# A change to a kernel

A Trainium2 kernel in Tile for eight cores. Each change is traced through the code before it is run; then its result is given, and at the end why.

## The inputs

From the reference program:

~~~python
D_MODEL = 1024
BATCH = 1
SEQ = 512
DEPTH = 2
N_EVEN = (DEPTH + 1) // 2
N_ODD = DEPTH // 2
A_HEADS = 8
A_HEAD_DIM = 64
IDX_HEADS = 4
IDX_DIM = 64
TOPK_MAX = 256
Q_BLOCK = 128
B_HEADS = 4
B_DK = 64
B_DV = 128
GLA_RANK = 16
GLA_TAU = 16.0
GLA_CHUNK = 64
C_WIDTH = D_MODEL
CONV_WIDTH = 31
REL_BUCKETS = 32
REL_MAX_EXACT = 16
REL_MAX_DIST = 128
EPS = 1e-6
A_W = A_HEADS * A_HEAD_DIM
B_KW = B_HEADS * B_DK
B_VW = B_HEADS * B_DV
EVEN_SPLIT = [A_W, A_W, A_W, A_W,
              IDX_HEADS * IDX_DIM, IDX_DIM, IDX_HEADS,
              B_KW, B_KW, B_VW, B_VW, GLA_RANK]
EVEN_COLS = int(sum(EVEN_SPLIT))
ODD_SPLIT = [C_WIDTH, C_WIDTH, C_WIDTH]
ODD_COLS = int(sum(ODD_SPLIT))
MIX_W = A_W + B_VW
kernel_name = "hybrid_dsa_gla_conformer_block"
_drawn_inputs = setup_float32
def setup_float32(seed: int = 0) -> dict:
    key = jax.random.key(0)
    ks = jax.random.split(key, 20)
    f32 = jnp.float32
    nrm = lambda k, shape, s: jax.random.normal(k, shape, f32) * s
    return {
        "x": nrm(ks[0], (BATCH, SEQ, D_MODEL), 1.0),
        "rel_bias": nrm(ks[1], (REL_BUCKETS, A_HEADS), 0.5),
        "norm_even": 1.0 + nrm(ks[2], (N_EVEN, D_MODEL), 0.02),
        "w_in_even": nrm(ks[3], (N_EVEN, D_MODEL, EVEN_COLS), D_MODEL ** -0.5),
        "w_gla_lr": nrm(ks[4], (N_EVEN, GLA_RANK, B_KW), GLA_RANK ** -0.5),
        "b_gla_lr": nrm(ks[5], (N_EVEN, B_KW), 0.1),
        "gla_norm": 1.0 + nrm(ks[6], (N_EVEN, B_DV), 0.02),
        "w_out_even": nrm(ks[7], (N_EVEN, MIX_W, D_MODEL), MIX_W ** -0.5),
        "norm_odd": 1.0 + nrm(ks[8], (N_ODD, D_MODEL), 0.02),
        "w_in_odd": nrm(ks[9], (N_ODD, D_MODEL, ODD_COLS), D_MODEL ** -0.5),
        "conv_w": nrm(ks[10], (N_ODD, CONV_WIDTH, C_WIDTH), CONV_WIDTH ** -0.5),
        "conv_b": nrm(ks[11], (N_ODD, C_WIDTH), 0.02),
        "conv_ln_g": 1.0 + nrm(ks[12], (N_ODD, C_WIDTH), 0.02),
        "conv_ln_b": nrm(ks[13], (N_ODD, C_WIDTH), 0.02),
        "w_out_odd": nrm(ks[14], (N_ODD, C_WIDTH, D_MODEL), C_WIDTH ** -0.5),
        "norm_f": 1.0 + nrm(ks[15], (D_MODEL,), 0.02),
    }
def setup_float32(seed=0):
    import zlib
    import numpy as np
    out = dict(_drawn_inputs(seed))
    spreads = {}
    factors = {'norm_even': 2.949,
     'b_gla_lr': 2.97,
     'gla_norm': 6.568,
     'norm_odd': 6.336,
     'conv_b': 4.409,
     'conv_ln_g': 7.643,
     'conv_ln_b': 8.0,
     'norm_f': 2.864}
    for name, (base, spread) in spreads.items():
        noise = np.random.default_rng([zlib.crc32(name.encode()), seed]).standard_normal(out[name].shape)
        drawn = base * np.exp(spread * noise) if base else spread * noise
        out[name] = __import__('jax').numpy.asarray(drawn.astype(out[name].dtype))
    for name, factor in factors.items():
        out[name] = (out[name] * factor).astype(out[name].dtype)
    return out
def setup_inputs():
    return {k: jnp.asarray(v).astype(jnp.bfloat16) for k, v in setup_float32(0).items()}
~~~

## The kernel

This version passes the check below.

~~~python
import math
from contextlib import ExitStack
import numpy as np
import ml_dtypes
from concourse import mybir
import concourse.bass as bass
BF = mybir.dt.bfloat16
F32 = mybir.dt.float32
I16 = mybir.dt.int16
AF = mybir.ActivationFunctionType
OP = mybir.AluOpType
AX = mybir.AxisListType
ALL = ("core_a", "core_b", "hbm")
GRP = [list(range(8))]
EPS = 1e-6
NEG = -30000.0
def input_shard_spec():
    return {
        "x": (None, ALL, None),
        "conv_w": (None, None, ALL),
        "conv_b": (None, ALL),
    }
def _bucket(d):
    if d < 16:
        return d
    v = np.float32(np.log(np.float32(d) / np.float32(16))) / np.float32(math.log(8.0)) * np.float32(16)
    return min(16 + int(np.float32(v)), 31)
def _consts():
    cb = np.zeros((128, 448), np.float32)
    i2 = np.concatenate([np.eye(64), np.eye(64)], 1)
    cb[:64, 0:128] = i2
    cb[64:, 128:256] = i2
    for j in range(2):
        cb[64 * j : 64 * j + 64, 256:320] = np.arange(64)[:, None] <= np.arange(64)[None, :]
        cb[64 * j : 64 * j + 64, 320 + 64 * j : 384 + 64 * j] = np.eye(64)[::-1]
    oh = np.zeros((33, 1024), np.float32)
    for u in range(1024):
        d = 511 - u
        oh[32 if d < 0 else _bucket(d), u] = 1.0
    tab = np.zeros((8, 16), np.float32)
    for c in range(8):
        tab[c, :8] = np.arange(8) < c
        tab[c, 8] = 64 * c
        tab[c, 9] = 64 * c - 320
    b16 = lambda a: a.astype(ml_dtypes.bfloat16)
    return b16(cb), b16(oh), tab
def kernel(tc, ins, outs):
    nc = tc.nc
    V, S, G, T = nc.vector, nc.scalar, nc.gpsimd, nc.tensor
    out = outs[0]
    cb_np, oh_np, tab_np = _consts()
    cb_d = nc.inline_tensor(cb_np, name="kc_bf")
    oh_d = nc.inline_tensor(oh_np, name="kc_oh")
    tab_d = nc.inline_tensor(tab_np, name="kc_tab")
    rdram = nc.dram_tensor("relbias_tab", [8, 1024], BF)
    ET = mybir.EngineType
    def gated(inst, dep):
        tc.add_manual_dep(inst.ins, dep.name, mybir.DependencyInfo(mybir.DependencyClass.Sync, mybir.DependencyReason.DATA), reason="queue order")
    with tc.sbuf_pool(name="sb", bufs=1) as P, tc.sbuf_pool(name="sw", bufs=4) as PW, tc.psum_pool(name="psl", bufs=4) as PL, tc.psum_pool(
        name="psa", bufs=4
    ) as PA, tc.manual_schedule(engines={ET.PE, ET.SP, ET.Activation, ET.DVE, ET.Pool}), ExitStack() as es:
        TAGS = {"junk0": "jk", "junk1": "jk", "junk2": "jk"}
        for a, b in (
            ("xg", "thg"),
            ("xh", "tht"),
            ("rl0", "dc"),
            ("rl1", "dg_"),
            ("bias", "nn"),
            ("cp", "sc"),
            ("oh", "x1"),
            ("rsb", "pay"),
            ("xl", "hn1"),
            ("az", "ln"),
            ("ez", "thl"),
            ("lz", "sl_"),
            ("nz", "xf"),
        ):
            TAGS[a] = TAGS[b] = "sh_" + a
        def st(shape, dt, name):
            if name in ("wk", "wv", "wq", "wqk", "wvb", "wga"):
                return PW.tile(shape, dt, name=name, tag="w8")
            return P.tile(shape, dt, name=name, tag=TAGS.get(name, name))
        def ps(shape, name, dt=F32):
            return PA.tile(shape, dt, name=name, tag="ps")
        def psl(shape, name, dt=F32):
            return PL.tile(shape, dt, name=name, tag="psl")
        kiA = st([64, 8, 64], F32, "kiA")
        kTA = st([128, 8, 256], BF, "kTA")
        vA = st([128, 4, 512], BF, "vA")
        kvA = st([128, 8, 260], BF, "kvA")
        h1A = st([128, 8, 512], BF, "h1A")
        rec = st([128, 8, 128], BF, "rec")
        yA = st([128, 8, 512], BF, "yA")
        RX = dict(kiA=kiA, kTA=kTA, vA=vA, kvA=kvA, h1A=h1A, rec=rec, yA=yA)
        cc = es.enter_context(tc.collective(replica_groups=GRP, shared_outs=[t[:] for t in RX.values()], sems=len(RX)))
        SEM = dict(zip(RX, cc.sems))
        mhalf = st([128, 1], F32, "mhalf")
        V.memset(mhalf[:], -0.5)
        warm = st([128, 1], F32, "warm")
        S.activation(warm[:], mhalf[:], AF.Exp)
        x2 = st([128, 512], BF, "x2")
        nc.sync.dma_start(out=x2[0:64, :], in_=ins["x"][0, :, 0:512])
        S.dma_start(out=x2[64:128, :], in_=ins["x"][0, :, 512:1024])
        vecg = st([8, 128], BF, "vecg")
        S.dma_start(out=vecg[:], in_=ins["norm_even"][0].rearrange("(k p) -> k p", p=128))
        we = ins["w_in_even"][0].rearrange("(k p) n -> p k n", p=128)
        wkw = st([128, 8, 68], BF, "wkw")
        nc.sync.dma_start(out=wkw[:], in_=we[:, :, 2304:2372])
        wqi = st([128, 8, 256], BF, "wqi")
        nc.sync.dma_start(out=wqi[:], in_=we[:, :, 2048:2304])
        cb = st([128, 448], BF, "cb")
        S.dma_start(out=cb[:], in_=cb_d[:, :])
        wglr = st([17, 256], BF, "wglr")
        S.dma_start(out=wglr[0:16, :], in_=ins["w_gla_lr"][0])
        S.dma_start(out=wglr[16:17, :], in_=ins["b_gla_lr"][0:1, :])
        dif = st([128, 256], F32, "dif")
        G.iota(dif[:], [[1, 256]], base=0, channel_multiplier=-1, allow_small_or_imprecise_dtypes=True)
        tb = st([128, 256], F32, "tb")
        for u in range(2):
            sl = slice(64 * u, 64 * u + 64)
            G.iota(tb[sl, :], [[1, 256]], base=1 + 256 * u, channel_multiplier=0, allow_small_or_imprecise_dtypes=True)
        G.tensor_scalar(tb[:], tb[:], -(2.0 ** -110), None, OP.mult)
        idt = st([128, 128], BF, "idt")
        wz = st([128, 512], BF, "wz")
        V.memset(wz[:], 0.0)
        V.tensor_scalar(idt[:], dif[:, 0:128], 0.0, None, OP.is_equal)
        ident = idt[:]
        id32 = st([128, 128], F32, "id32")
        V.tensor_scalar(id32[:], dif[:, 0:128], 0.0, None, OP.is_equal)
        pairm = st([128, 2, 64], F32, "pairm")
        V.tensor_tensor(
            pairm[:], id32[:, 0:64].unsqueeze(1).to_broadcast([128, 2, 64]), id32[:, 64:128].unsqueeze(1).to_broadcast([128, 2, 64]), OP.add
        )
        ones32 = st([64, 128], F32, "ones32")
        V.memset(ones32[:], 1.0)
        def spin(n, name):
            p_ = ps([128, 512], "spin" + name)
            for i in range(n):
                T.matmul(p_[:], lhsT=wz[:, 0:128], rhs=wz[:], start=True, stop=True)
        spin(6, "0")
        pid = nc.sync.partition_id()
        tab = st([128, 16], F32, "tab")
        nc.sync.dma_start(out=tab[:], in_=tab_d[bass.ds(pid, 1), :].to_broadcast([128, 16]))
        relb = st([33, 8], BF, "relb")
        V.memset(relb[32:33, :], NEG)
        G.dma_start(out=relb[0:32, :], in_=ins["rel_bias"][:, :])
        oh = st([33, 1024], BF, "oh")
        G.dma_start(out=oh[:], in_=oh_d[:, :])
        i2l = cb[:, 0:128]
        i2u = cb[:, 128:256]
        tri = cb[:, 256:320]
        rev = cb[:, 320:448]
        ones_k = st([128, 128], BF, "ones_k")
        V.memset(ones_k[:], 1.0 / 1024.0)
        def rms_scale(ss, name):
            pt = ps([128, 1], name + "_ps")
            T.matmul(pt[:], lhsT=pairm[:].rearrange("p a t -> p (a t)"), rhs=ss[:], start=True, stop=True)
            ms = st([128, 1], F32, name + "_ms")
            V.tensor_scalar(ms[:], pt[:], 1.0 / 1024.0, EPS, OP.mult, OP.add)
            r = st([128, 1], F32, name + "_r")
            G.tensor_tensor(r[:], ms[:], mhalf[:], OP.pow)
            return r
        def col_bcast(col, n, name):
            d = st([n, n], F32, name + "_d")
            V.tensor_scalar(d[:], id32[0:n, 0:n], col, None, OP.mult)
            pt = ps([128, n], name + "_p")
            T.matmul(pt[:], lhsT=ones32[0:n, :], rhs=d[:], start=True, stop=True)
            return pt
        def gcol(v, base):
            return v[:, base : base + 8].rearrange("p (nh j) -> p j nh", nh=2).unsqueeze(3).to_broadcast([128, 4, 2, 64])
        junk0 = st([128, 512], BF, "junk0")
        ss0 = st([128, 1], F32, "ss0")
        S.activation(junk0[:], x2[:], AF.Square, accum_out=ss0[:])
        pt0 = ps([128, 4, 128], "pt0", BF)
        for j in range(4):
            T.transpose(pt0[:, j, :], x2[:, 128 * j : 128 * j + 128], ident)
        pv = ps([128, 8], "pv", BF)
        T.transpose(pv[:], vecg[:], ident[0:8, 0:8])
        vg = st([128, 8], F32, "vg")
        V.tensor_copy(vg[:], pv[:])
        xg = st([128, 4, 2, 64], F32, "xg")
        V.tensor_tensor(xg[:], pt0[:].rearrange("p j (nh t) -> p j nh t", nh=2), gcol(vg, 0), OP.mult)
        r0 = rms_scale(ss0, "r0")
        spin(3, "a")
        xh = st([128, 4, 2, 64], BF, "xh")
        S.copy(xh[:], xg[:])
        xl = st([128, 4, 2, 64], BF, "xl")
        V.tensor_tensor(xl[:], xg[:], xh[:], OP.subtract)
        pr0 = col_bcast(r0[0:64, :], 64, "r0b")
        rbc = st([128, 64], F32, "rbc")
        S.copy(rbc[:], pr0[:])
        def hk(k):
            return hT[:, k % 4, k // 4, :]
        def proj_T(dst_ps, w, c0, m):
            for k in range(8):
                T.matmul(dst_ps, lhsT=w[:, k, c0 : c0 + m], rhs=hk(k), start=(k == 0), stop=(k == 7))
        def xparts():
            for a, xt in enumerate((xh, xl)):
                for k in range(8):
                    yield a * 8 + k, k, xt[:, k % 4, k // 4, :]
        pki = ps([64, 64], "pki")
        for i, k, xk in xparts():
            T.matmul(pki[:], lhsT=wkw[:, k, 0:64], rhs=xk, start=(i == 0), stop=(i == 15))
        kiT = st([64, 64], F32, "kiT")
        t_ki = V.tensor_tensor(kiT[:], pki[:], rbc[0:64, :], OP.mult).ins
        cc.remote_dma_broadcast_einops(kiA[:], kiT[:], remote_sem=SEM["kiA"], repeat="R p f -> S p R f")
        cc.wait_inc(SEM["kiA"], 16, acquire=[kiA[:]])
        hT = st([128, 4, 2, 64], BF, "hT")
        G.tensor_tensor(
            hT[:].rearrange("p j n t -> p (j n) t"), xg[:].rearrange("p j n t -> p (j n) t"), rbc[:].unsqueeze(1).to_broadcast([128, 8, 64]), OP.mult
        )
        cp = st([128, 256], F32, "cp")
        for u in range(2):
            sl = slice(64 * u, 64 * u + 64)
            V.tensor_scalar(cp[sl, :], dif[sl, :], tab[sl, 8 + u : 9 + u], -1.0e30, OP.is_gt, OP.mult)
        V.tensor_tensor(cp[:], cp[:], tb[:], OP.add)
        pqi = ps([64, 4, 64], "pqi")
        for h in range(4):
            for i, k, xk in xparts():
                T.matmul(pqi[:, h, :], lhsT=wqi[:, k, 64 * h : 64 * h + 64], rhs=xk, start=(i == 0), stop=(i == 15))
        qiT = st([64, 4, 64], F32, "qiT")
        S.copy(qiT[:], pqi[:])
        pw = ps([128, 4], "pw")
        for j in range(2):
            for i, k, xk in xparts():
                T.matmul(pw[64 * j : 64 * j + 64, :], lhsT=xk, rhs=wkw[:, k, 64:68], start=(i == 0), stop=(i == 15))
        wcol = st([128, 4], F32, "wcol")
        V.tensor_copy(wcol[:], pw[:])
        wd = st([128, 2, 64], F32, "wd")
        for pr in range(2):
            for j in range(2):
                sl = slice(64 * j, 64 * j + 64)
                V.tensor_scalar(wd[sl, pr, :], ident[sl, 64 * j : 64 * j + 64], wcol[sl, 2 * pr + j : 2 * pr + j + 1], None, OP.mult)
        def wload(name, c0, dep=None):
            w = st([128, 8, 512], BF, name)
            d = nc.sync.dma_start(out=w[:], in_=we[:, :, c0 : c0 + 512])
            if dep is not None:
                gated(d, dep)
            return w
        wgb = st([128, 8, 528], BF, "wgb")
        nc.sync.dma_start(out=wgb[:], in_=we[:, :, 3396:3924])
        wqk = wload("wqk", 2372, t_ki)
        wvb = wload("wvb", 2884)
        wk = wload("wk", 512)
        kif = kiA[:].rearrange("p r t -> p (r t)")
        pscore = ps([128, 256], "pscore")
        T.matmul(pscore[:], lhsT=id32[:], rhs=cp[:], start=True, stop=False, skip_group_check=True)
        rl = []
        for pr in range(2):
            psc = ps([128, 512], f"psc{pr}")
            T.matmul(psc[:], lhsT=qiT[:, 2 * pr : 2 * pr + 2, :].rearrange("p h t -> p (h t)"), rhs=kif, start=True, stop=True)
            r = st([128, 512], F32, f"rl{pr}")
            if pr == 0:
                S.activation(r[:], psc[:], AF.Relu)
            else:
                V.tensor_scalar(r[:], psc[:], 0.0, None, OP.max)
            rl.append(r)
        for pr in range(2):
            for u in range(2):
                T.matmul(
                    pscore[64 * u : 64 * u + 64, :],
                    lhsT=wd[:, pr, :],
                    rhs=rl[pr][:, 256 * u : 256 * u + 256],
                    start=False,
                    stop=(pr == 1),
                    skip_group_check=True,
                )
        work = st([128, 256], F32, "work")
        sc = st([128, 256], F32, "sc")
        srt = st([128, 16, 8], F32, "srt")
        for b in range(16):
            srct = pscore if b == 0 else work
            V.max(srt[:, b, :], srct[:])
            if b == 0:
                S.copy(sc[:], pscore[:])
            if b < 15:
                V.match_replace(out=work[:], in_to_replace=srt[:, b, :], in_values=srct[:], imm_value=-3.0e38)
        srf = srt[:].rearrange("p b e -> p (b e)")
        swp = st([128, 128], F32, "swp")
        V.tensor_copy(swp[0:64, :], srf[64:128, ::-1])
        V.tensor_copy(swp[64:128, :], srf[0:64, ::-1])
        top = st([128, 128], F32, "top")
        V.tensor_tensor(top[:], srf, swp[:], OP.max)
        thr = st([128, 1], F32, "thr")
        V.tensor_reduce(thr[:], top[:], AX.X, OP.min)
        pen = st([128, 256], BF, "pen")
        V.tensor_scalar(pen[:], sc[:], thr[:], NEG, OP.is_lt, OP.mult)
        tri32 = st([64, 64], F32, "tri32")
        G.tensor_scalar(tri32[:], tri[0:64, :], -1.0, None, OP.mult)
        lrT = st([17, 64], BF, "lrT")
        G.memset(lrT[:], 1.0)
        sf = [st([128, 2, 16], F32, f"sf{i}") for i in range(4)]
        for t in sf:
            G.memset(t[:], 0.0)
        plr = ps([16, 64], "plr")
        proj_T(plr[:], wgb, 512, 16)
        S.copy(lrT[0:16, :], plr[:])
        pz = ps([64, 256], "pz")
        T.matmul(pz[:], lhsT=lrT[:], rhs=wglr[:], start=True, stop=True)
        az = st([64, 256], F32, "az")
        S.activation(az[:], pz[:], AF.Abs)
        ez = st([64, 256], F32, "ez")
        S.activation(ez[:], az[:], AF.Exp, scale=-1.0)
        nz = st([64, 256], F32, "nz")
        S.activation(nz[:], pz[:], AF.Relu, scale=-1.0)
        lz = st([64, 256], F32, "lz")
        S.activation(lz[:], ez[:], AF.Ln, bias=1.0)
        la = st([64, 256], F32, "la")
        G.tensor_tensor(la[:], nz[:], lz[:], OP.add)
        pqk = ps([128, 4, 64], "pqk")
        for i in (2, 3, 0, 1):
            proj_T(pqk[:, i, :], wqk, 128 * i, 128)
        qkb = st([128, 4, 64], F32, "qkb")
        S.copy(qkb[:, 2:4], pqk[:, 2:4])
        S.mul(qkb[:, 0:2], pqk[:, 0:2], 0.125)
        pvb = ps([128, 512], "pvb")
        for k in range(8):
            for j in range(2):
                T.matmul(pvb[64 * j : 64 * j + 64, :], lhsT=hk(k), rhs=wvb[:, k, :], start=(k == 0), stop=(k == 7))
        pbc = ps([128, 2, 64], "pbc")
        for hp in range(2):
            T.matmul(pbc[:, hp, :], lhsT=la[:, 128 * hp : 128 * hp + 128], rhs=tri32[:], start=True, stop=True)
        bc = st([128, 2, 2, 32], F32, "bc")
        S.copy(bc[:].rearrange("p a s t -> p a (s t)"), pbc[:])
        dm = st([128, 2, 2, 32], F32, "dm")
        ref = bc[:, :, :, 15:16]
        G.tensor_tensor(dm[:], bc[:], ref.to_broadcast([128, 2, 2, 32]), OP.subtract)
        dmc = st([128, 2, 2, 32], F32, "dmc")
        G.tensor_scalar(dmc[:], dm[:], 640.0, -640.0, OP.min, OP.max)
        e2 = st([128, 2, 2, 32], F32, "e2")
        S.activation(e2[:], dmc[:], AF.Exp, scale=-1.0 / 16)
        fin = st([128, 3, 2, 2], F32, "fin")
        refs = bc[:, :, :, 15]
        G.tensor_copy(fin[:, 0], refs)
        G.tensor_tensor(fin[:, 1], bc[:, :, 1, 31:32].to_broadcast([128, 2, 2]), refs, OP.subtract)
        G.tensor_tensor(fin[:, 2], bc[:, :, 1, 15:16].to_broadcast([128, 2, 2]), refs, OP.subtract)
        fex = st([128, 3, 2, 2], F32, "fex")
        S.activation(fex[:], fin[:], AF.Exp, scale=1.0 / 16)
        vb = st([128, 512], BF, "vb")
        S.copy(vb[:], pvb[:])
        q1 = st([128, 2, 2, 32], BF, "q1")
        k1 = st([128, 2, 2, 32], BF, "k1")
        fl = lambda t: t[:].rearrange("p a s t -> p (a s t)")
        G.tensor_tensor(fl(k1), qkb[:, 2:4].rearrange("p a t -> p (a t)"), fl(e2), OP.mult)
        q2 = st([128, 2, 2, 32], BF, "q2")
        k2 = st([128, 2, 2, 32], BF, "k2")
        kB = st([128, 2, 2, 32], BF, "kB")
        def fbc(i):
            return fex[:, i].unsqueeze(3).to_broadcast([128, 2, 2, 32])
        G.tensor_tensor(k2[:], k1[:], fbc(1), OP.mult)
        pgb = ps([128, 256], "pgb")
        for k in range(8):
            for hp in range(2):
                T.matmul(pgb[64 * hp : 64 * hp + 64, :], lhsT=hk(k), rhs=wgb[:, k, 256 * hp : 256 * hp + 256], start=(k == 0), stop=(k == 7))
        rsb = st([8, 1024], BF, "rsb")
        for n2 in range(2):
            pr8 = ps([8, 512], f"pr8{n2}")
            T.matmul(pr8[:], lhsT=relb[:], rhs=oh[:, 512 * n2 : 512 * n2 + 512], start=True, stop=True)
            S.copy(rsb[:, 512 * n2 : 512 * n2 + 512], pr8[:])
        nc.sync.dma_start(out=rdram[:, :], in_=rsb[:])
        bias = st([128, 4, 512], BF, "bias")
        for j in range(2):
            src = bass.AP(rdram, pid * (-64) + (448 + 1024 * j), [[1, 64], [2048, 4], [1, 512]])
            nc.sync.dma_start(out=bias[64 * j : 64 * j + 64], in_=src)
        wq = wload("wq", 0)
        pkt = ps([64, 2, 128], "pkt", BF)
        for hp in range(2):
            T.transpose(pkt[:, hp, :], k2[:, hp].rearrange("p s t -> p (s t)"), ident)
        kk = st([64, 2, 128], BF, "kk")
        S.copy(kk[:], pkt[:])
        pkv = ps([128, 2, 128], "pkv")
        for hp in range(2):
            for j in range(2):
                h = 2 * hp + j
                T.matmul(pkv[64 * j : 64 * j + 64, hp, :], lhsT=kk[:, hp, 64 * j : 64 * j + 64], rhs=vb[0:64, 128 * h : 128 * h + 128], start=True, stop=True)
        kvs = st([128, 260], BF, "kvs")
        G.tensor_copy(kvs[:, 256:258], bc[:, :, 1, 31])
        G.tensor_tensor(kvs[:, 258:260], bc[:, :, 1, 31], kvs[:, 256:258], OP.subtract)
        t_kv = S.copy(kvs[:, 0:256], pkv[:].rearrange("p a e -> p (a e)")).ins
        cc.remote_dma_broadcast_einops(kvA[:], kvs[:], remote_sem=SEM["kvA"], repeat="R p f -> S p R f")
        cc.wait_inc(SEM["kvA"], 16, acquire=[kvA[:]])
        e1 = st([128, 2, 2, 32], F32, "e1")
        S.activation(e1[:], dmc[:], AF.Exp, scale=1.0 / 16)
        pk = ps([128, 4, 64], "pk")
        for hp in range(4):
            proj_T(pk[:, hp, :], wk, 128 * hp, 128)
        kT = st([128, 4, 64], BF, "kT")
        t_k = S.copy(kT[:], pk[:]).ins
        cc.remote_dma_broadcast_einops(kTA[:], kT[:].rearrange("p h t -> p (h t)"), remote_sem=SEM["kTA"], repeat="R p f -> S p R f")
        cc.wait_inc(SEM["kTA"], 16, acquire=[kTA[:]])
        wv = wload("wv", 1024, t_k)
        vec = st([57, 128], BF, "vec")
        nc.sync.dma_start(out=vec[0:8, :], in_=ins["norm_odd"][0].rearrange("(k p) -> k p", p=128))
        nc.sync.dma_start(out=vec[8:16, :], in_=ins["conv_ln_g"][0].rearrange("(k p) -> k p", p=128))
        nc.sync.dma_start(out=vec[16:24, :], in_=ins["conv_ln_b"][0].rearrange("(k p) -> k p", p=128))
        nc.sync.dma_start(out=vec[24:25, :], in_=ins["gla_norm"][0:1, :])
        nc.sync.dma_start(out=vec[25:26, :], in_=ins["conv_b"][0:1, :])
        nc.sync.dma_start(out=vec[26:57, :], in_=ins["conv_w"][0])
        nf = st([128, 512], BF, "nf")
        for nh in range(2):
            nc.sync.dma_start(
                out=nf[64 * nh : 64 * nh + 64, :],
                in_=ins["norm_f"][nh * 512 : nh * 512 + 512].unsqueeze(0).to_broadcast([64, 512]),
            )
        wga = wload("wga", 1536)
        G.tensor_tensor(fl(q1), qkb[:, 0:2].rearrange("p a t -> p (a t)"), fl(e1), OP.mult)
        G.tensor_tensor(kB[:], k1[:], fbc(2), OP.mult)
        G.tensor_tensor(q2[:], q1[:], fbc(0), OP.mult)
        thb = st([128, 256], F32, "thb")
        S.activation(thb[:], pgb[:], AF.Tanh, scale=0.5)
        gbs = st([128, 256], F32, "gbs")
        S.copy(gbs[:], pgb[:])
        gb1 = st([128, 256], F32, "gb1")
        S.activation(gb1[:], thb[:], AF.Identity, bias=1.0)
        pat = ps([128, 2, 64], "pat")
        for hp in range(2):
            for j in range(2):
                sl = slice(64 * j, 64 * j + 64)
                T.matmul(pat[sl, hp, 0:32], lhsT=k1[sl, hp].rearrange("p s t -> p (s t)"), rhs=q1[sl, hp, 0, :], start=True, stop=True)
                T.matmul(pat[sl, hp, 32:64], lhsT=kB[sl, hp].rearrange("p s t -> p (s t)"), rhs=q1[sl, hp, 1, :], start=True, stop=True)
        at = st([128, 2, 64], BF, "at")
        at0 = st([128, 2, 64], BF, "at0")
        S.copy(at0[:], pat[:])
        G.tensor_tensor(at[:], at0[:], tri.unsqueeze(1).to_broadcast([128, 2, 64]), OP.mult)
        mskb = tab[:, 0:8].unsqueeze(1).to_broadcast([128, 2, 8])
        bla = st([128, 2, 8], F32, "bla")
        kvt = kvA[:, :, 256:260].rearrange("p m (i a) -> p i a m", i=2)
        G.tensor_tensor(bla[:], kvt[:, 0], kvt[:, 1], OP.add)
        G.tensor_tensor(sf[0][:, :, 0:7], bla[:, :, 1:8], mskb[:, :, 1:8], OP.mult)
        for i, d in enumerate((1, 2, 4)):
            G.tensor_tensor(sf[i + 1][:, :, 0:8], sf[i][:, :, 0:8], sf[i][:, :, d : d + 8], OP.add)
        wex = st([128, 2, 8], F32, "wex")
        S.activation(wex[:], sf[3][:, :, 0:8], AF.Exp, scale=1.0 / 16)
        wm = st([128, 8, 2], F32, "wm")
        G.tensor_tensor(wm[:].rearrange("p m a -> p a m"), wex[:], mskb, OP.mult)
        qw = st([128, 8, 2, 64], BF, "qw")
        G.tensor_tensor(
            qw[:],
            q2[:].rearrange("p a s t -> p a (s t)").unsqueeze(1).to_broadcast([128, 8, 2, 64]),
            wm[:].unsqueeze(3).to_broadcast([128, 8, 2, 64]),
            OP.mult,
        )
        gb2 = st([128, 256], F32, "gb2")
        G.tensor_tensor(gb2[:], gb1[:], gbs[:], OP.mult)
        pq = ps([128, 4, 64], "pq")
        for hp in range(4):
            proj_T(pq[:, hp, :], wq, 128 * hp, 128)
        qT = st([128, 4, 64], BF, "qT")
        S.mul(qT[:], pq[:], 0.125)
        lg = []
        for hp in range(4):
            pl = psl([128, 512], f"lg{hp}")
            T.matmul(pl[:], lhsT=rev, rhs=bias[:, hp, :], start=True, stop=False, skip_group_check=True)
            for j in range(2):
                sl = slice(64 * j, 64 * j + 64)
                T.matmul(
                    pl[sl, :],
                    lhsT=qT[sl, hp, :],
                    rhs=kTA[sl, :, 64 * hp : 64 * hp + 64],
                    start=False,
                    stop=False,
                    skip_group_check=True,
                )
            lg.append(pl)
        pobs = [ps([128, 128], f"pob{j}") for j in range(2)]
        for m in range(-1, 8):
            for h in range(4):
                hp, j = h // 2, h % 2
                sl = slice(64 * j, 64 * j + 64)
                po_ = pobs[j][64 * hp : 64 * hp + 64, :]
                if m < 0:
                    T.matmul(po_, lhsT=at[sl, hp, :], rhs=vb[sl, 128 * h : 128 * h + 128], start=True, stop=False)
                else:
                    T.matmul(po_, lhsT=qw[sl, m, hp, :], rhs=kvA[sl, m, 128 * hp : 128 * hp + 128], start=False, stop=(m == 7))
        sso = st([128, 2], F32, "sso")
        jo = st([128, 128], BF, "jo")
        for j in range(2):
            S.activation(jo[:], pobs[j][:], AF.Square, accum_out=sso[:, j : j + 1])
        mso = st([128, 2], F32, "mso")
        G.tensor_scalar(mso[:], sso[:], 1.0 / 128.0, EPS, OP.mult, OP.add)
        rso = st([128, 2], F32, "rso")
        G.tensor_tensor(rso[:], mso[:], mhalf[:].to_broadcast([128, 2]), OP.pow)
        pvv = ps([128, 256], "pvv")
        for k in range(8):
            for nh in range(2):
                T.matmul(pvv[64 * nh : 64 * nh + 64, :], lhsT=hk(k), rhs=wv[:, k, 256 * nh : 256 * nh + 256], start=(k == 0), stop=(k == 7))
        vo = st([64, 512], BF, "vo")
        S.copy(vo[:, 0:256], pvv[0:64, :])
        t_v = S.copy(vo[:, 256:512], pvv[64:128, :]).ins
        cc.remote_dma_broadcast_einops(vA[:], vo[:], remote_sem=SEM["vA"], repeat="R (q p) f -> S (R p) q f", sizes={"q": 4, "p": 16})
        cc.wait_inc(SEM["vA"], 16, acquire=[vA[:]])
        obn = st([128, 256], BF, "obn")
        for j in range(2):
            S.mul(obn[:, 128 * j : 128 * j + 128], pobs[j][:], rso[:, j : j + 1])
        ob = st([128, 256], BF, "ob")
        G.tensor_tensor(ob[:], gb2[:], obn[:], OP.mult)
        woe = st([128, 8, 1024], BF, "woe")
        for kh in (1, 0):
            d = nc.sync.dma_start(
                out=woe[:, 4 * kh : 4 * kh + 4], in_=ins["w_out_even"][0, 512 * kh : 512 * kh + 512].rearrange("(k p) n -> p k n", p=128)
            )
            gated(d, t_v)
        wodd = st([128, 3, 8, 128], BF, "wodd")
        wo_src = ins["w_in_odd"][0].rearrange("(k p) n -> p k n", p=128)
        for g3 in range(3):
            nc.sync.dma_start(out=wodd[:, g3], in_=wo_src[:, :, bass.ds(pid * 128 + g3 * 1024, 128)])
        pvt = ps([128, 57], "pvt", BF)
        T.transpose(pvt[:], vec[:], ident[0:57, 0:57])
        vt = st([128, 57], F32, "vt")
        S.copy(vt[:], pvt[:])
        gn2 = st([128, 1], F32, "gn2")
        G.tensor_scalar(gn2[:], vt[:, 24:25], 0.5, None, OP.mult)
        mix = st([128, 8, 64], BF, "mix")
        for hp in range(4):
            T.matmul(lg[hp][:, 0:256], lhsT=i2l, rhs=pen[:], start=False, stop=False, skip_group_check=True)
            T.matmul(lg[hp][:, 256:512], lhsT=i2u, rhs=pen[:], start=False, stop=True, skip_group_check=True)
        pga = ps([128, 4, 64], "pga")
        for hp in range(4):
            proj_T(pga[:, hp, :], wga, 128 * hp, 128)
        sm = st([128, 4], F32, "sm")
        p, ptp = [], []
        for hp in range(4):
            mx = st([128, 1], F32, f"mx{hp}")
            V.tensor_reduce(mx[:], lg[hp][:], AX.X, OP.max, negate=True)
            p_ = st([128, 4, 8, 16], BF, f"p{hp}")
            S.activation(p_[:], lg[hp][:].rearrange("p (r q s) -> p q r s", r=8, q=4), AF.Exp, bias=mx[:], accum_out=sm[:, hp : hp + 1])
            p.append(p_)
        tha = st([128, 4, 64], F32, "tha")
        S.activation(tha[:], pga[:], AF.Tanh, scale=0.5)
        pT = st([128, 4, 4, 128], BF, "pT")
        poa = ps([128, 4, 64], "poa")
        for hp in range(4):
            rs = st([128, 1], F32, f"rs{hp}")
            V.reciprocal(rs[:], sm[:, hp : hp + 1])
            dr = st([128, 128], BF, f"dr{hp}")
            V.tensor_scalar(dr[:], ident, rs[:], None, OP.mult)
            pt_ = psl([128, 4, 128], f"ptp{hp}")
            for q in range(4):
                T.matmul(pt_[:, q, :], lhsT=p[hp][:, q].rearrange("p r s -> p (r s)"), rhs=dr[:], start=True, stop=True)
            ptp.append(pt_)
            if hp == 1:
                V.tensor_copy(pT[:, 0], ptp[0][:])
        S.copy(pT[:, 1], ptp[1][:])
        V.tensor_copy(pT[:, 2], ptp[2][:])
        S.copy(pT[:, 3], ptp[3][:])
        sga = st([128, 4, 64], F32, "sga")
        V.scalar_tensor_tensor(
            sga[:].rearrange("p h t -> p (h t)"), tha[:].rearrange("p h t -> p (h t)"), 1.0, pga[:].rearrange("p h t -> p (h t)"), OP.add, OP.mult
        )
        pmb = ps([128, 2, 128], "pmb", BF)
        for j in range(2):
            T.transpose(pmb[:, j, :], ob[:, 128 * j : 128 * j + 128], ident)
        S.mul(mix[:, 4:8, :].rearrange("p (a j) t -> p j a t", a=2), pmb[:].rearrange("p j (a t) -> p j a t", a=2), gn2[:])
        px1 = ps([128, 512], "px1")
        def out0(ks):
            for k in ks:
                for nh in range(2):
                    T.matmul(
                        px1[64 * nh : 64 * nh + 64, :], lhsT=mix[:, k, :], rhs=woe[:, k, 512 * nh : 512 * nh + 512], start=(k == 4), stop=(k == 3)
                    )
        out0(range(4, 8))
        for hp in range(4):
            for j in range(2):
                h = 2 * hp + j
                for q in range(4):
                    T.matmul(
                        poa[64 * j : 64 * j + 64, hp, :],
                        lhsT=vA[:, q, 64 * h : 64 * h + 64],
                        rhs=pT[:, hp, q, 64 * j : 64 * j + 64],
                        start=(q == 0),
                        stop=(q == 3),
                    )
        V.scalar_tensor_tensor(mix[:, 0:4, :], poa[:], 0.5, sga[:], OP.mult, OP.mult)
        out0(range(0, 4))
        x1 = st([128, 512], F32, "x1")
        V.tensor_tensor(x1[:], px1[:], x2[:], OP.add)
        ss1 = st([128, 1], F32, "ss1")
        junk1 = st([128, 512], BF, "junk1")
        S.activation(junk1[:], x1[:], AF.Square, accum_out=ss1[:])
        r1 = rms_scale(ss1, "r1")
        hn1 = st([128, 512], BF, "hn1")
        V.tensor_scalar(hn1[:], x1[:], r1[:], None, OP.mult)
        pt1 = ps([128, 4, 128], "pt1", BF)
        for j in range(4):
            T.transpose(pt1[:, j, :], hn1[:, 128 * j : 128 * j + 128], ident)
        h1 = st([128, 4, 2, 64], BF, "h1")
        t_h1 = V.tensor_tensor(h1[:], pt1[:].rearrange("p j (nh t) -> p j nh t", nh=2), gcol(vt, 0), OP.mult).ins
        cc.remote_dma_broadcast_einops(h1A[:], h1[:].rearrange("p j n t -> p (j n t)"), remote_sem=SEM["h1A"], repeat="R p f -> S p R f")
        cc.wait_inc(SEM["h1A"], 16, acquire=[h1A[:]])
        dg = st([128, 31, 128], BF, "dg")
        wc2 = st([128, 31], F32, "wc2")
        G.tensor_scalar(wc2[:], vt[:, 26:57], 0.5, None, OP.mult)
        for i in range(31):
            S.mul(dg[:, i, :], ident, wc2[:, i : i + 1])
        upad = st([128, 30 + 512], BF, "upad")
        G.memset(upad[:, 0:30], 0.0)
        woo = st([128, 8, 1024], BF, "woo")
        d = nc.sync.dma_start(out=woo[:], in_=ins["w_out_odd"][0].rearrange("(k p) n -> p k n", p=128))
        gated(d, t_h1)
        spin(16, "2")
        pp = []
        for g3 in range(3):
            pg = psl([128, 512], f"pp{g3}")
            for k in range(8):
                kc = ((k % 4) * 2 + k // 4) * 64
                T.matmul(pg[:], lhsT=wodd[:, g3, k, :], rhs=h1A[:, :, kc : kc + 64], start=(k == 0), stop=(k == 7))
            pp.append(pg)
        thg = st([128, 512], F32, "thg")
        S.activation(thg[:], pp[1][:], AF.Tanh, scale=0.5)
        V.scalar_tensor_tensor(upad[:, 30:542], thg[:], 1.0, pp[0][:], OP.add, OP.mult)
        pay = st([128, 8, 2, 64], BF, "pay")
        tht = st([128, 512], F32, "tht")
        S.activation(tht[:], pp[2][:], AF.Tanh, scale=0.5)
        V.scalar_tensor_tensor(
            pay[:, :, 1, :], tht[:].rearrange("p (r t) -> p r t", r=8), 1.0, pp[2][:].rearrange("p (r t) -> p r t", r=8), OP.add, OP.mult
        )
        py = psl([128, 512], "py")
        for i in range(31):
            T.matmul(py[:], lhsT=dg[:, i, :], rhs=upad[:, i : i + 512], start=(i == 0), stop=(i == 30))
        S.activation(pay[:, :, 0, :], py[:].rearrange("p (r t) -> p r t", r=8), AF.Identity, bias=vt[:, 25:26])
        cc.remote_dma_broadcast_einops(rec[:], pay[:].rearrange("p r a t -> p r (a t)"), remote_sem=SEM["rec"], rearrange="R p S f -> S p R f")
        cc.wait_inc(SEM["rec"], 16, acquire=[rec[:]])
        pmu = ps([128, 64], "pmu")
        for k in range(8):
            T.matmul(pmu[:], lhsT=ones_k[:], rhs=rec[:, k, 0:64], start=(k == 0), stop=(k == 7))
        dc = st([128, 8, 64], F32, "dc")
        V.tensor_tensor(dc[:], rec[:, :, 0:64], pmu[:].unsqueeze(1).to_broadcast([128, 8, 64]), OP.subtract)
        dsq = st([128, 8, 64], BF, "dsq")
        S.activation(dsq[:], dc[:], AF.Square)
        pva = ps([64, 1], "pva")
        for k in range(8):
            T.matmul(pva[:], lhsT=dsq[:, k, :], rhs=ones_k[:, 0:1], start=(k == 0), stop=(k == 7))
        rv = st([64, 1], F32, "rv")
        va = st([64, 1], F32, "va")
        V.tensor_scalar(va[:], pva[:], EPS, None, OP.add)
        G.tensor_tensor(rv[:], va[:], mhalf[0:64, :], OP.pow)
        dg_ = st([128, 8, 64], F32, "dg_")
        V.tensor_tensor(dg_[:], dc[:], vt[:, 8:16].unsqueeze(2).to_broadcast([128, 8, 64]), OP.mult)
        prv = col_bcast(rv[:], 64, "rvb")
        nn = st([128, 8, 64], F32, "nn")
        V.tensor_tensor(nn[:], dg_[:], prv[:].unsqueeze(1).to_broadcast([128, 8, 64]), OP.mult)
        ln = st([128, 8, 64], F32, "ln")
        V.tensor_tensor(ln[:], nn[:], vt[:, 16:24].unsqueeze(2).to_broadcast([128, 8, 64]), OP.add)
        thl = st([128, 8, 64], F32, "thl")
        S.activation(thl[:], ln[:], AF.Tanh, scale=0.5)
        sl_ = st([128, 8, 64], F32, "sl_")
        G.tensor_tensor(sl_[:], ln[:], rec[:, :, 64:128], OP.mult)
        f = st([128, 8, 64], BF, "f")
        V.scalar_tensor_tensor(f[:], thl[:], 1.0, sl_[:], OP.add, OP.mult)
        px2 = ps([128, 512], "px2")
        for k in range(8):
            for nh in range(2):
                T.matmul(px2[64 * nh : 64 * nh + 64, :], lhsT=f[:, k, :], rhs=woo[:, k, 512 * nh : 512 * nh + 512], start=(k == 0), stop=(k == 7))
        xf = st([128, 512], F32, "xf")
        V.scalar_tensor_tensor(xf[:], px2[:], 0.25, x1[:], OP.mult, OP.add)
        ss2 = st([128, 1], F32, "ss2")
        junk2 = st([128, 512], BF, "junk2")
        S.activation(junk2[:], xf[:], AF.Square, accum_out=ss2[:])
        r2 = rms_scale(ss2, "r2")
        yo = st([128, 512], BF, "yo")
        V.scalar_tensor_tensor(yo[:], xf[:], r2[:], nf[:], OP.mult, OP.mult)
        cc.remote_dma_broadcast_einops(yA[:], yo[:], remote_sem=SEM["yA"], repeat="R p f -> S p R f")
        cc.wait_inc(SEM["yA"], 16, acquire=[yA[:]])
        ov = out[0].rearrange("(r t) (n c) -> n t r c", r=8, n=2)
        for nh in range(2):
            (nc.sync if nh == 0 else S).dma_start(out=ov[nh], in_=yA[64 * nh : 64 * nh + 64])
~~~

## The check

Each version is built for the chip and then run in the instruction-level simulator with its race detector on. The run must end, and the outputs must be finite and agree with the reference within bounds. A version can fail by a data race, a semaphore race, a deadlock, NaN or inf, wrong values, a read of memory that it has not written, or a refusal by the build. The simulator fills memory that was never written with NaN and refuses most reads of bytes that still belong to an earlier tile. Tile gives a tile its slot at its first write; tiles of one tag take their slots in the order in which the code first writes them, while other ready work may be reordered; a deadlock over slots is found when the kernel is built.

## Change 1, to the kernel above

~~~diff
--- before.py
+++ after.py
@@ -26,13 +26,21 @@
     v = np.float32(np.log(np.float32(d) / np.float32(16))) / np.float32(math.log(8.0)) * np.float32(16)
     return min(16 + int(np.float32(v)), 31)
 def _consts():
-    cb = np.zeros((128, 448), np.float32)
+    cb = np.zeros((128, 520), np.float32)
     i2 = np.concatenate([np.eye(64), np.eye(64)], 1)
     cb[:64, 0:128] = i2
     cb[64:, 128:256] = i2
     for j in range(2):
         cb[64 * j : 64 * j + 64, 256:320] = np.arange(64)[:, None] <= np.arange(64)[None, :]
         cb[64 * j : 64 * j + 64, 320 + 64 * j : 384 + 64 * j] = np.eye(64)[::-1]
+    le = lambda t: -(np.arange(64)[:, None] <= np.asarray(t)[None, :]).astype(np.float32)
+    t = np.arange(64)
+    mid = np.array([15, 47])
+    cb[:64, 448:512] = le(t) - le(mid[t // 32])
+    cb[:64, 512:514] = le(mid)
+    cb[:64, 514:516] = le([63, 63]) - le(mid)
+    cb[:64, 516:518] = le([47, 47]) - le(mid)
+    cb[:64, 518:519] = le([63])
     oh = np.zeros((33, 1024), np.float32)
     for u in range(1024):
         d = 511 - u
@@ -96,8 +104,7 @@
         SEM = dict(zip(RX, cc.sems))
         mhalf = st([128, 1], F32, "mhalf")
         V.memset(mhalf[:], -0.5)
-        warm = st([128, 1], F32, "warm")
-        S.activation(warm[:], mhalf[:], AF.Exp)
+        S.preload_act_table_set("natural_log_exp_and_others")
         x2 = st([128, 512], BF, "x2")
         nc.sync.dma_start(out=x2[0:64, :], in_=ins["x"][0, :, 0:512])
         S.dma_start(out=x2[64:128, :], in_=ins["x"][0, :, 512:1024])
@@ -108,7 +115,7 @@
         nc.sync.dma_start(out=wkw[:], in_=we[:, :, 2304:2372])
         wqi = st([128, 8, 256], BF, "wqi")
         nc.sync.dma_start(out=wqi[:], in_=we[:, :, 2048:2304])
-        cb = st([128, 448], BF, "cb")
+        cb = st([128, 520], BF, "cb")
         S.dma_start(out=cb[:], in_=cb_d[:, :])
         wglr = st([17, 256], BF, "wglr")
         S.dma_start(out=wglr[0:16, :], in_=ins["w_gla_lr"][0])
@@ -150,6 +157,7 @@
         i2u = cb[:, 128:256]
         tri = cb[:, 256:320]
         rev = cb[:, 320:448]
+        cum = cb[0:64, 448:519]
         ones_k = st([128, 128], BF, "ones_k")
         V.memset(ones_k[:], 1.0 / 1024.0)
         def rms_scale(ss, name):
@@ -174,6 +182,7 @@
         pt0 = ps([128, 4, 128], "pt0", BF)
         for j in range(4):
             T.transpose(pt0[:, j, :], x2[:, 128 * j : 128 * j + 128], ident)
+        spin(1, "z")
         pv = ps([128, 8], "pv", BF)
         T.transpose(pv[:], vecg[:], ident[0:8, 0:8])
         vg = st([128, 8], F32, "vg")
@@ -224,6 +233,11 @@
         for j in range(2):
             for i, k, xk in xparts():
                 T.matmul(pw[64 * j : 64 * j + 64, :], lhsT=xk, rhs=wkw[:, k, 64:68], start=(i == 0), stop=(i == 15))
+        rsb = st([8, 1024], BF, "rsb")
+        for n2 in range(2):
+            pr8 = ps([8, 512], f"pr8{n2}")
+            T.matmul(pr8[:], lhsT=relb[:], rhs=oh[:, 512 * n2 : 512 * n2 + 512], start=True, stop=True)
+            S.copy(rsb[:, 512 * n2 : 512 * n2 + 512], pr8[:])
         wcol = st([128, 4], F32, "wcol")
         V.tensor_copy(wcol[:], pw[:])
         wd = st([128, 2, 64], F32, "wd")
@@ -242,6 +256,12 @@
         wqk = wload("wqk", 2372, t_ki)
         wvb = wload("wvb", 2884)
         wk = wload("wk", 512)
+        nc.sync.dma_start(out=rdram[:, :], in_=rsb[:])
+        wq = wload("wq", 0)
+        bias = st([128, 4, 512], BF, "bias")
+        for j in range(2):
+            src = bass.AP(rdram, pid * (-64) + (448 + 1024 * j), [[1, 64], [2048, 4], [1, 512]])
+            nc.sync.dma_start(out=bias[64 * j : 64 * j + 64], in_=src)
         kif = kiA[:].rearrange("p r t -> p (r t)")
         pscore = ps([128, 256], "pscore")
         T.matmul(pscore[:], lhsT=id32[:], rhs=cp[:], start=True, stop=False, skip_group_check=True)
@@ -265,28 +285,8 @@
                     stop=(pr == 1),
                     skip_group_check=True,
                 )
-        work = st([128, 256], F32, "work")
-        sc = st([128, 256], F32, "sc")
-        srt = st([128, 16, 8], F32, "srt")
-        for b in range(16):
-            srct = pscore if b == 0 else work
-            V.max(srt[:, b, :], srct[:])
-            if b == 0:
-                S.copy(sc[:], pscore[:])
-            if b < 15:
-                V.match_replace(out=work[:], in_to_replace=srt[:, b, :], in_values=srct[:], imm_value=-3.0e38)
-        srf = srt[:].rearrange("p b e -> p (b e)")
-        swp = st([128, 128], F32, "swp")
-        V.tensor_copy(swp[0:64, :], srf[64:128, ::-1])
-        V.tensor_copy(swp[64:128, :], srf[0:64, ::-1])
-        top = st([128, 128], F32, "top")
-        V.tensor_tensor(top[:], srf, swp[:], OP.max)
-        thr = st([128, 1], F32, "thr")
-        V.tensor_reduce(thr[:], top[:], AX.X, OP.min)
-        pen = st([128, 256], BF, "pen")
-        V.tensor_scalar(pen[:], sc[:], thr[:], NEG, OP.is_lt, OP.mult)
-        tri32 = st([64, 64], F32, "tri32")
-        G.tensor_scalar(tri32[:], tri[0:64, :], -1.0, None, OP.mult)
+        cum32 = st([64, 71], F32, "cum32")
+        G.tensor_copy(cum32[:], cum)
         lrT = st([17, 64], BF, "lrT")
         G.memset(lrT[:], 1.0)
         sf = [st([128, 2, 16], F32, f"sf{i}") for i in range(4)]
@@ -303,44 +303,58 @@
         S.activation(ez[:], az[:], AF.Exp, scale=-1.0)
         nz = st([64, 256], F32, "nz")
         S.activation(nz[:], pz[:], AF.Relu, scale=-1.0)
+        work = st([128, 256], F32, "work")
+        sc = st([128, 256], F32, "sc")
+        srt = st([128, 16, 8], F32, "srt")
+        for b in range(16):
+            srct = pscore if b == 0 else work
+            V.max(srt[:, b, :], srct[:])
+            if b < 15:
+                V.match_replace(out=work[:], in_to_replace=srt[:, b, :], in_values=srct[:], imm_value=-3.0e38)
+            if b == 0:
+                S.copy(sc[:], pscore[:])
+        srf = srt[:].rearrange("p b e -> p (b e)")
+        swp = st([128, 128], F32, "swp")
+        V.tensor_copy(swp[0:64, :], srf[64:128, ::-1])
+        V.tensor_copy(swp[64:128, :], srf[0:64, ::-1])
+        top = st([128, 128], F32, "top")
+        V.tensor_tensor(top[:], srf, swp[:], OP.max)
+        thr = st([128, 1], F32, "thr")
+        V.tensor_reduce(thr[:], top[:], AX.X, OP.min)
+        pen = st([128, 256], BF, "pen")
+        V.tensor_scalar(pen[:], sc[:], thr[:], NEG, OP.is_lt, OP.mult)
         lz = st([64, 256], F32, "lz")
         S.activation(lz[:], ez[:], AF.Ln, bias=1.0)
-        la = st([64, 256], F32, "la")
-        G.tensor_tensor(la[:], nz[:], lz[:], OP.add)
         pqk = ps([128, 4, 64], "pqk")
         for i in (2, 3, 0, 1):
             proj_T(pqk[:, i, :], wqk, 128 * i, 128)
         qkb = st([128, 4, 64], F32, "qkb")
         S.copy(qkb[:, 2:4], pqk[:, 2:4])
         S.mul(qkb[:, 0:2], pqk[:, 0:2], 0.125)
+        pbc = ps([128, 2, 71], "pbc")
+        for hp in range(2):
+            for z, zt in enumerate((nz, lz)):
+                T.matmul(pbc[:, hp, :], lhsT=zt[:, 128 * hp : 128 * hp + 128], rhs=cum32[:], start=(z == 0), stop=(z == 1))
+        dm = st([128, 2, 64], F32, "dm")
+        S.copy(dm[:], pbc[:, :, 0:64])
+        dmk = st([128, 2, 64], F32, "dmk")
+        G.tensor_scalar(dmk[:], dm[:], -640.0, None, OP.max)
+        dmq = st([128, 2, 64], F32, "dmq")
+        fex = st([128, 3, 2, 2], F32, "fex")
+        S.activation(fex[:].rearrange("p i a s -> p a i s"), pbc[:, :, 64:70].rearrange("p a (i s) -> p a i s", i=3), AF.Exp, scale=1.0 / 16)
+        bl = st([128, 2], F32, "bl")
+        S.copy(bl[:], pbc[:, :, 70])
+        e2 = st([128, 2, 2, 32], F32, "e2")
+        fl = lambda t: t[:].rearrange("p a s t -> p (a s t)")
+        S.activation(fl(e2), dmk[:].rearrange("p a t -> p (a t)"), AF.Exp, scale=-1.0 / 16)
         pvb = ps([128, 512], "pvb")
         for k in range(8):
             for j in range(2):
                 T.matmul(pvb[64 * j : 64 * j + 64, :], lhsT=hk(k), rhs=wvb[:, k, :], start=(k == 0), stop=(k == 7))
-        pbc = ps([128, 2, 64], "pbc")
-        for hp in range(2):
-            T.matmul(pbc[:, hp, :], lhsT=la[:, 128 * hp : 128 * hp + 128], rhs=tri32[:], start=True, stop=True)
-        bc = st([128, 2, 2, 32], F32, "bc")
-        S.copy(bc[:].rearrange("p a s t -> p a (s t)"), pbc[:])
-        dm = st([128, 2, 2, 32], F32, "dm")
-        ref = bc[:, :, :, 15:16]
-        G.tensor_tensor(dm[:], bc[:], ref.to_broadcast([128, 2, 2, 32]), OP.subtract)
-        dmc = st([128, 2, 2, 32], F32, "dmc")
-        G.tensor_scalar(dmc[:], dm[:], 640.0, -640.0, OP.min, OP.max)
-        e2 = st([128, 2, 2, 32], F32, "e2")
-        S.activation(e2[:], dmc[:], AF.Exp, scale=-1.0 / 16)
-        fin = st([128, 3, 2, 2], F32, "fin")
-        refs = bc[:, :, :, 15]
-        G.tensor_copy(fin[:, 0], refs)
-        G.tensor_tensor(fin[:, 1], bc[:, :, 1, 31:32].to_broadcast([128, 2, 2]), refs, OP.subtract)
-        G.tensor_tensor(fin[:, 2], bc[:, :, 1, 15:16].to_broadcast([128, 2, 2]), refs, OP.subtract)
-        fex = st([128, 3, 2, 2], F32, "fex")
-        S.activation(fex[:], fin[:], AF.Exp, scale=1.0 / 16)
         vb = st([128, 512], BF, "vb")
         S.copy(vb[:], pvb[:])
         q1 = st([128, 2, 2, 32], BF, "q1")
         k1 = st([128, 2, 2, 32], BF, "k1")
-        fl = lambda t: t[:].rearrange("p a s t -> p (a s t)")
         G.tensor_tensor(fl(k1), qkb[:, 2:4].rearrange("p a t -> p (a t)"), fl(e2), OP.mult)
         q2 = st([128, 2, 2, 32], BF, "q2")
         k2 = st([128, 2, 2, 32], BF, "k2")
@@ -352,17 +366,6 @@
         for k in range(8):
             for hp in range(2):
                 T.matmul(pgb[64 * hp : 64 * hp + 64, :], lhsT=hk(k), rhs=wgb[:, k, 256 * hp : 256 * hp + 256], start=(k == 0), stop=(k == 7))
-        rsb = st([8, 1024], BF, "rsb")
-        for n2 in range(2):
-            pr8 = ps([8, 512], f"pr8{n2}")
-            T.matmul(pr8[:], lhsT=relb[:], rhs=oh[:, 512 * n2 : 512 * n2 + 512], start=True, stop=True)
-            S.copy(rsb[:, 512 * n2 : 512 * n2 + 512], pr8[:])
-        nc.sync.dma_start(out=rdram[:, :], in_=rsb[:])
-        bias = st([128, 4, 512], BF, "bias")
-        for j in range(2):
-            src = bass.AP(rdram, pid * (-64) + (448 + 1024 * j), [[1, 64], [2048, 4], [1, 512]])
-            nc.sync.dma_start(out=bias[64 * j : 64 * j + 64], in_=src)
-        wq = wload("wq", 0)
         pkt = ps([64, 2, 128], "pkt", BF)
         for hp in range(2):
             T.transpose(pkt[:, hp, :], k2[:, hp].rearrange("p s t -> p (s t)"), ident)
@@ -374,13 +377,15 @@
                 h = 2 * hp + j
                 T.matmul(pkv[64 * j : 64 * j + 64, hp, :], lhsT=kk[:, hp, 64 * j : 64 * j + 64], rhs=vb[0:64, 128 * h : 128 * h + 128], start=True, stop=True)
         kvs = st([128, 260], BF, "kvs")
-        G.tensor_copy(kvs[:, 256:258], bc[:, :, 1, 31])
-        G.tensor_tensor(kvs[:, 258:260], bc[:, :, 1, 31], kvs[:, 256:258], OP.subtract)
+        G.tensor_copy(kvs[:, 256:258], bl[:])
+        G.tensor_tensor(kvs[:, 258:260], bl[:], kvs[:, 256:258], OP.subtract)
+        G.tensor_scalar(dmq[:], dm[:], 640.0, None, OP.min)
         t_kv = S.copy(kvs[:, 0:256], pkv[:].rearrange("p a e -> p (a e)")).ins
         cc.remote_dma_broadcast_einops(kvA[:], kvs[:], remote_sem=SEM["kvA"], repeat="R p f -> S p R f")
         cc.wait_inc(SEM["kvA"], 16, acquire=[kvA[:]])
         e1 = st([128, 2, 2, 32], F32, "e1")
-        S.activation(e1[:], dmc[:], AF.Exp, scale=1.0 / 16)
+        S.activation(fl(e1), dmq[:].rearrange("p a t -> p (a t)"), AF.Exp, scale=1.0 / 16)
+        S.preload_act_table_set("exp_and_others")
         pk = ps([128, 4, 64], "pk")
         for hp in range(4):
             proj_T(pk[:, hp, :], wk, 128 * hp, 128)
~~~

### Trace

1. Diff in order.
 - `_consts`: `cb` widens from 448 to 520 columns; columns 448:519 get negated step functions and differences of them.
 - `warm` and its Exp go; `S.preload_act_table_set("natural_log_exp_and_others")` enters.
 - The `cb` tile widens and the view `cum = cb[0:64, 448:519]` is added.
 - `spin(1, "z")` takes one more tile of PSUM tag "ps".
 - The `rsb`, `pr80`, `pr81` block moves up behind `pw`; the `rdram` write, `wq` and `bias` loads move up behind `wk`.
 - The top-k block moves behind `nz`, with `S.copy(sc)` now after the first `match_replace`.
 - `tri32`, `la`, `bc`, `fin`, `dmc` go; `cum32`, `dmk`, `dmq`, `bl` come; `pbc` becomes [128, 2, 71] and moves ahead of `pvb`; `fl` moves up.
 - `kvs[:, 256:260]` reads `bl`; `dmq` is written there; `e1` reads `dmq`; a second preload names "exp_and_others".

2. Constants. `-(...).astype(np.float32)` negates after the cast, so le(t)[s] = -(s <= t). The shapes are (64, 64) into 448:512, (64, 2) into each of 512:514, 514:516 and 516:518, and (64, 1) into 518:519. That totals 71 columns, ending at 519 of 520. All entries are -1, 0 or 1, exact in bf16. The DMA `cb_d[:, :]` fills all 520 columns, and `G.tensor_copy(cum32[:], cum)` writes every byte of `cum32` before the matmuls read it.

3. Does the new product equal the old sums? The old `la = nz + lz` times `-tri` gave bc(t). The new pair of matmuls adds `nz` (z=0, start) and `lz` (z=1, stop), by linearity the same sum.
 - Column t is bc(t) - bc(mid), with mid 15 for t < 32 and 47 otherwise. The old `ref = bc[:, :, :, 15:16]` of a (2, 32) split is also 15 and 47.
 - Columns 64:66 are bc(mid), 66:68 are bc(63)-bc(mid), 68:70 are bc(47)-bc(mid): old `fin` rows 0, 1, 2. Column 70 is bc(63), old `bc[:, :, 1, 31]`.
 - The `fex` output view "p a i s" and the input (i s) split are both [128, 2, 3, 2], so `fex[:, i]` keeps its meaning.

4. Clamps. `e2` uses exp(-dmk/16) with dmk >= -640, at most e^40. `e1` uses exp(dmq/16) with dmq <= 640, also at most e^40. The dropped sides only let values underflow toward 0. No inf arises there, and old values below e^-40 were negligible.

5. PSUM bits in `pbc`. Two groups share one bank of 2 x 71 x 4 = 568 bytes. Order: hp=0 z=0 start, z=1 stop, then hp=1 z=0 start. Does the second start destroy the first sum? The Trainium skill's PSUM page says `first_mm` clears bits, not data, over the bank. Group hp=0 has finished by then, so its data stays.

6. PSUM slots, tag "ps", four buffers. Tiles now run `pw, pr80, pr81, pscore, psc0, psc1, plr, pz, pqk, pbc, pvb, pgb, pkt, pkv`. `pscore` is read last by `S.copy(sc)`, which on S now follows `az`, `ez`, `nz`, all needing `pz`. Four tiles separate `pscore` from `pz`. Would strict rotation make `pz` wait for `pscore`, closing a cycle through S? In the earlier version, `pgb` is followed by `pr80, pr81, pkt, pkv`; `pkv` is four later, yet `pgb` is read by `thb` and `gbs`, which on S come after the copy of `pkv` into `kvs`. Rotation would have deadlocked there, so slots come from whatever is free. For `pz`, `psc0` is free after S's `rl0`, which precedes `S.copy(lrT...)`. No cycle.

7. The rest of the slot walk.
 - `pscore` needs a slot among `pki`, `pqi`, `pw`, `pr80`, `pr81` and earlier: `pki` is freed by `t_ki`, `pqi` by `qiT`, both ahead of it.
 - At `pvb`, `pscore, pqk, pbc, pvb` make four at worst. `pgb` then waits for `qkb` or `sc`, and S reaches both with no later PE work: `sc` needs only V's first max and replace, `qkb` needs `pqk`.
 - `pkt` and `pkv` wait at most on readers `qkb`, `dm`, `fex`, `bl`, `vb`, all earlier on S than `kk`. The `spinz` tile has no reader and is released after its matmul.

8. PSUM collision between V and S on `pscore`: max, match_replace and `S.copy(sc)` are on two engines in one bank. Tile serializes same-bank accesses of two engines, so the copy is ordered behind V's read. `match_replace` writes `work`, not `pscore`, so `sc` still gets the raw scores. `sc` shares its slot with `cp`, whose last reader, the id32 matmul, is before `pscore` finishes.

9. Moved bias path. `relb` and `oh` are loaded by G early; the `pr8` matmuls depend on them. S writes `rsb`; SP writes `rdram` after it, then loads `wq`, then reads `rdram` into `bias`. The two DMAs share a queue, and the skill's DMA page says that gives no write-to-read order. The order has to come from the completion wait for the access to `rdram`; `rdram` is one named tensor whose write precedes the read in the trace, so the RAW edge is drawn, and `wq` between them removes nothing.

10. Tags. "w8" is still first written in order `wqk, wvb, wk, wq, wv, wga`; `wq` is the fourth of four, so it waits for none. `rsb`/`pay`, `bias`/`nn`, `oh`/`x1`, `nz`/`xf`, `lz`/`sl_` keep their early-then-late order. The `rdram` write on SP stalls on `rsb`, which needs nothing SP issues later.

11. Cross-engine cycle over `dm`: S writes `dm`; G makes `dmk`; S does `fex`, `bl`, then `e2`; G does `k1`, `k2`; PE makes `pkt`, `pkv`; G does the `kvs` tail, then `dmq`; S copies `kvs`, then `e1` waits for `dmq`. Each edge runs forward in program order. G touches only SBUF: S moved `dm` and `bl` out of PSUM.

12. Removed names: `tri32`, `la`, `bc`, `refs`, `fin`, `dmc`, `warm` have no remaining reader. `fl` is defined before its first use at `e2`. `dmq` is declared early but written in full before `e1`. New SBUF is smaller than what leaves (`la` alone is 1 KiB).

13. Table preloads. The first names a set with exp and ln, the second one with exp and tanh; the skill says the cheap functions are in every set, and that a load is put before any activation that needs one. Whether the builder has this method lies outside the printed lines.

14. Weighing. The riskiest new access is `pz` being allocated while `pscore` waits for a later S copy; the free slot of `psc0` closes it, and the `pgb`/`pkv` pattern shows the allocator works that way. No other step leaves a fault, so the forecast is a pass, with the remaining doubt on the preload call.

Verdict before the run: it passes the check (chance of passing: 86 in 100).

### Result

The version passed the check.

## Why change 1 passed

A near version read memory that it had not written, or went out of bounds:

~~~text
concourse.bass_interp.WorkerFailure: Worker process crashed during simulation: 1 (exit code 1), 2 (exit code 1), 3 (exit code 1), 4 (exit code 1), 6 (exit code 1), 7 (exit code 1), 8 (exit code 1)
Worker 1 raised RuntimeError: Attempt to read data for sbuf tensor sc_375 (id: 57) accessed memory that's potentially conflicting with
- cp_228 (line 90, id: 43)
(The other workers' errors are in this exception's `raised`, and on stderr.)
~~~

From that version to this one:

~~~diff
--- before.py
+++ after.py
@@ -286,22 +286,4 @@
                     skip_group_check=True,
                 )
-        work = st([128, 256], F32, "work")
-        sc = st([128, 256], F32, "sc")
-        srt = st([128, 16, 8], F32, "srt")
-        for b in range(16):
-            srct = pscore if b == 0 else work
-            V.max(srt[:, b, :], srct[:])
-            if b < 15:
-                V.match_replace(out=work[:], in_to_replace=srt[:, b, :], in_values=srct[:], imm_value=-3.0e38)
-        srf = srt[:].rearrange("p b e -> p (b e)")
-        swp = st([128, 128], F32, "swp")
-        V.tensor_copy(swp[0:64, :], srf[64:128, ::-1])
-        V.tensor_copy(swp[64:128, :], srf[0:64, ::-1])
-        top = st([128, 128], F32, "top")
-        V.tensor_tensor(top[:], srf, swp[:], OP.max)
-        thr = st([128, 1], F32, "thr")
-        V.tensor_reduce(thr[:], top[:], AX.X, OP.min)
-        pen = st([128, 256], BF, "pen")
-        V.tensor_scalar(pen[:], sc[:], thr[:], NEG, OP.is_lt, OP.mult)
         cum32 = st([64, 71], F32, "cum32")
         G.tensor_copy(cum32[:], cum)
@@ -322,5 +304,24 @@
         nz = st([64, 256], F32, "nz")
         S.activation(nz[:], pz[:], AF.Relu, scale=-1.0)
-        S.copy(sc[:], pscore[:])
+        work = st([128, 256], F32, "work")
+        sc = st([128, 256], F32, "sc")
+        srt = st([128, 16, 8], F32, "srt")
+        for b in range(16):
+            srct = pscore if b == 0 else work
+            V.max(srt[:, b, :], srct[:])
+            if b < 15:
+                V.match_replace(out=work[:], in_to_replace=srt[:, b, :], in_values=srct[:], imm_value=-3.0e38)
+            if b == 0:
+                S.copy(sc[:], pscore[:])
+        srf = srt[:].rearrange("p b e -> p (b e)")
+        swp = st([128, 128], F32, "swp")
+        V.tensor_copy(swp[0:64, :], srf[64:128, ::-1])
+        V.tensor_copy(swp[64:128, :], srf[0:64, ::-1])
+        top = st([128, 128], F32, "top")
+        V.tensor_tensor(top[:], srf, swp[:], OP.max)
+        thr = st([128, 1], F32, "thr")
+        V.tensor_reduce(thr[:], top[:], AX.X, OP.min)
+        pen = st([128, 256], BF, "pen")
+        V.tensor_scalar(pen[:], sc[:], thr[:], NEG, OP.is_lt, OP.mult)
         lz = st([64, 256], F32, "lz")
         S.activation(lz[:], ez[:], AF.Ln, bias=1.0)
~~~

What broke in the near version was `sc`, which shares one slot with `cp` through `("cp", "sc")`. The passing version places `S.copy(sc[:], pscore[:])` inside the top-k loop at b == 0, so the only write of `sc` stands before its only read, `V.tensor_scalar(pen[:], sc[:], thr[:], NEG, OP.is_lt, OP.mult)`. Tile therefore gives `sc` the slot after `cp`'s last reader, the `id32` matmul, and makes `pen` wait for the copy.

The near version kept the top-k block with the `pen` line early and put `S.copy(sc[:], pscore[:])` after `nz`. There `pen` reads a tile that has not been written, so nothing has moved the slot from `cp` to `sc`. The message says this: a read of `sc` conflicts with `cp`. The deciding rule is the stated check: a tile gets its slot at its first write, and most reads of bytes that still belong to an earlier tile are refused, the read by `pen` among them.

The move of the whole block behind `nz` also leaves `pscore` held longer than in the kernel before the change, while `pz` takes a slot of tag "ps"; the pass shows that this closes no cycle.

On a chip. No chip run of this version is shown, and a pass in the simulator leaves that open.

The trace in hindsight. The forecast was right. Step 8 decided it: it names the slot shared with `cp` and puts the raw scores in `sc`, though it does not say that the write precedes the `pen` read. Step 7, "At `pvb`, `pscore, pqk, pbc, pvb` make four at worst", overcounts by one, harmlessly: the z=1 matmuls into `pbc` read `lz`, which S makes after the copy into `sc`, so with S and PE in code order `pscore`, like `plr` and `pz`, has been read for the last time before `pvb` is written, and `pgb` need not wait for `sc`. False in detail, without effect on the forecast: step 6, "Four tiles separate `pscore` from `pz`": three stand between (`psc0`, `psc1`, `plr`), and `pz` is the fourth after `pscore`. Step 5: 568 bytes is what `pbc` takes per partition of a 2 KiB bank. Step 4: the old clamp held the factors at e^-40 or more, so no old value lay below that; it is the new values that may. Step 6's inference from `pgb` and `pkv` about free slots holds if S keeps code order, which the step takes for granted; the build passing settles the doubt over a cycle. The pass also settles the preload call of step 13.

To carry over. When a block moves past a line that fills a tile it reads, check that the first write still precedes the first read in the code, above all where the tile shares a tag with an earlier one.
